# A change to a kernel

A Trainium2 kernel in raw Bass. Each change is traced through the code before it is run; then its result is given, and at the end why.

## The inputs

From the reference program:

~~~python
D_MODEL = 1024
BATCH = 1
SEQ = 256
DEPTH = 1
DEC_BATCH = 8
DEC_SEQ = 8
PAST_LEN = 2048
PAGE_SIZE = 128
LRU_WIDTH = D_MODEL
LRU_HEADS = 16
LRU_BLOCK = LRU_WIDTH // LRU_HEADS
LRU_C = 8.0
CONV_A_WIDTH = 4
SC_WIDTH = D_MODEL
CONV_B_WIDTH = 3
IN_WIDTH = 2 * LRU_WIDTH + 3 * SC_WIDTH + 2 * D_MODEL
N_EXPERTS = 32
TOP_K = 4
D_FF = D_MODEL
SWIGLU_LIMIT = 7.0
SWIGLU_ALPHA = 1.702
MOE_BLOCK = 128
LN_EPS = 1e-5
DEEPNORM_ALPHA = (2.0 * DEPTH) ** 0.25
DEEPNORM_BETA = (8.0 * DEPTH) ** -0.25
kernel_name = "hawk_shortconv_moe_deepnorm_step"
_drawn_inputs = setup_inputs
def setup_inputs(seed: int = 0) -> dict:
    key = jax.random.key(seed)
    ks = jax.random.split(key, 26)
    nrm = lambda k, shape, scale: scale * jax.random.normal(k, shape, jnp.float32)
    u = jax.random.uniform(ks[9], (DEPTH, LRU_WIDTH), jnp.float32, 0.9, 0.999)
    a0 = u ** (1.0 / LRU_C)
    lru_lambda = jnp.log(a0) - jnp.log1p(-a0)
    return {
        "x_prompt": nrm(ks[0], (BATCH, SEQ, D_MODEL), 1.0),
        "x_sample": nrm(ks[1], (DEC_BATCH, DEC_SEQ, D_MODEL), 1.0),
        "state_rglru_h": nrm(ks[2], (DEPTH, DEC_BATCH, LRU_WIDTH), 0.5),
        "state_rglru_conv": nrm(ks[3], (DEPTH, DEC_BATCH, CONV_A_WIDTH - 1, LRU_WIDTH), 1.0),
        "state_shortconv": nrm(ks[4], (DEPTH, DEC_BATCH, CONV_B_WIDTH - 1, SC_WIDTH), 1.0),
        "w_in": nrm(ks[5], (DEPTH, D_MODEL, IN_WIDTH), D_MODEL ** -0.5),
        "b_in": nrm(ks[6], (DEPTH, IN_WIDTH), 0.02),
        "conv_a_w": nrm(ks[7], (DEPTH, CONV_A_WIDTH, LRU_WIDTH), CONV_A_WIDTH ** -0.5),
        "conv_a_b": nrm(ks[8], (DEPTH, LRU_WIDTH), 0.02),
        "lru_wa": nrm(ks[10], (DEPTH, LRU_HEADS, LRU_BLOCK, LRU_BLOCK), LRU_BLOCK ** -0.5),
        "lru_ba": nrm(ks[11], (DEPTH, LRU_WIDTH), 0.02),
        "lru_wx": nrm(ks[12], (DEPTH, LRU_HEADS, LRU_BLOCK, LRU_BLOCK), LRU_BLOCK ** -0.5),
        "lru_bx": nrm(ks[13], (DEPTH, LRU_WIDTH), 0.02),
        "lru_lambda": lru_lambda,
        "conv_b_w": nrm(ks[14], (DEPTH, CONV_B_WIDTH, SC_WIDTH), CONV_B_WIDTH ** -0.5),
        "w_out": nrm(ks[15], (DEPTH, D_MODEL, D_MODEL), DEEPNORM_BETA * D_MODEL ** -0.5),
        "ln1_g": 1.0 + nrm(ks[16], (DEPTH, D_MODEL), 0.02),
        "ln1_b": nrm(ks[17], (DEPTH, D_MODEL), 0.02),
        "router_w": nrm(ks[18], (DEPTH, D_MODEL, N_EXPERTS), D_MODEL ** -0.5),
        "router_b": nrm(ks[19], (DEPTH, N_EXPERTS), 0.01),
        "w_gu": nrm(ks[20], (DEPTH, N_EXPERTS, D_MODEL, 2 * D_FF), D_MODEL ** -0.5),
        "b_gu": nrm(ks[21], (DEPTH, N_EXPERTS, 2 * D_FF), 0.02),
        "w_down": nrm(ks[22], (DEPTH, N_EXPERTS, D_FF, D_MODEL), DEEPNORM_BETA * D_FF ** -0.5),
        "b_down": nrm(ks[23], (DEPTH, N_EXPERTS, D_MODEL), 0.02),
        "ln2_g": 1.0 + nrm(ks[24], (DEPTH, D_MODEL), 0.02),
        "ln2_b": nrm(ks[25], (DEPTH, D_MODEL), 0.02),
    }
def setup_inputs(seed=0):
    import zlib
    import numpy as np
    out = dict(_drawn_inputs(seed))
    spreads = {}
    factors = {'lru_ba': 8.0,
     'lru_bx': 7.129,
     'router_b': 3.084,
     'b_gu': 8.0,
     'b_down': 6.379,
     'ln2_g': 2.85,
     'ln2_b': 2.807}
    for name, (base, spread) in spreads.items():
        noise = np.random.default_rng([zlib.crc32(name.encode()), seed]).standard_normal(out[name].shape)
        drawn = base * np.exp(spread * noise) if base else spread * noise
        out[name] = __import__('jax').numpy.asarray(drawn.astype(out[name].dtype))
    for name, factor in factors.items():
        out[name] = (out[name] * factor).astype(out[name].dtype)
    return out
~~~

## The kernel

This version passes the check below. Parts that the changes do not touch are left out, as marked.

~~~python
from contextlib import ExitStack
import concourse.bass as bass
from concourse import mybir
P = 128
D = 1024
KC = D // P
SEQ, DB, DS = 256, 8, 8
NS = DB * DS
T = SEQ + NS
TILES = [(0, P), (P, P), (2 * P, NS)]
IN_W = 7 * D
NP = 7 * KC
RING = 4
PB = 4
SLOTS, UNITS = 10, 6
WIDE = 4 * D
LOOP = 14
ALONE = (0, LOOP, LOOP + 2)
AHEAD = 3
NE, TOPK, FF = 32, 4, 1024
ROWS = 64
MAX_EXTRA = T * TOPK // ROWS
NB = (T + ROWS - 1) // ROWS
HALF = 512
ALPHA = 2.0 ** 0.25
EPS = 1e-5
LIMIT, SW_ALPHA = 7.0, 1.702
XA, GA, BG, CG, V, MA, MB = range(7)
ORDER = [XA, CG, V, GA, BG, MA, MB]
CAW, CAB, LBA, LBX, LAM, CBW, BIN = 0, 32, 40, 48, 56, 64, 88
NPRM = BIN + 7 * KC
ALU = mybir.AluOpType
ACT = mybir.ActivationFunctionType
AX_X = mybir.AxisListType.X
# ... lines 35 to 37 left out
U32 = mybir.dt.uint32
ds = bass.ds
XB, TB, CB = 2, 3, (4, 6, 4)
LAST_SUMS = ((1, 6), (0, 4), (2, 0))
T_ORDER = (2, 0, 1)
XT_BANK = {2: 5, 0: 0, 1: 2}
PREV, LIST = LOOP - 1, 24
class Chain:
    def __init__(self, eng, sem):
        self.eng, self.sem, self.n, self.off = eng, sem, 0, 0
    def __call__(self, ins):
        ins.then_inc(self.sem, 1)
        self.n += 1
        self.eng.wait_ge(self.sem, self.off + self.n)
def hybrid_layer(nc, x_prompt, x_sample, state_h, state_conv, state_sc, w_in, b_in, conv_a_w,
# ... lines 53 to 57 left out
    with ctx:
        def sb(name, shape, dt=F32):
            return ctx.enter_context(nc.sbuf_tensor(name, shape, dt))
        def sem(name):
            return ctx.enter_context(nc.semaphore(name))
        base = -(-nc.sbuf_base // 32) * 32
        size = (nc.sbuf_usable_end - base) // 32 * 32
        ctx.enter_context(nc.sbuf_tensor("arena", [P, size // 4], F32))
        slot = 4 * WIDE
        XT, X1 = SLOTS * slot, SLOTS * slot + 12 * D
        MID = X1 + 12 * D
        MID_SIZE = 10 * D
        at = [MID + MID_SIZE]
        def place(name, shape, offset, dt=F32):
            return nc.alloc_sbuf_tensor_at(name, shape, dt, offset=base + offset)
        def small_tile(name, shape, dt=F32):
            n = 4
            for d in shape[1:]:
                n *= d
            at[0] += -(-n // 32) * 32
            assert at[0] <= size, at[0] - size
            return place(name, shape, at[0] - -(-n // 32) * 32, dt)
# ... lines 80 to 86 left out
        def in_dsm(n):
            dat[0] += n
            assert dat[0] <= 2 * D
            return dsm[:, dat[0] - n:dat[0]]
# ... lines 91 to 109 left out
        xT = place("xT", [P, KC, T], MID)
# ... lines 111 to 113 left out
        posT4 = small_tile("posT4", [P, T], F32R)
        ident = small_tile("ident", [P, P])
        onehotT = small_tile("onehotT", [P, 2, T], F32R)
        upper = place("upper", [P, P], at[0] - 8 * T)
        ones = place("ones", [P, P], at[0] - 8 * T + 4 * P)
        rb = place("rb", [P, NE], at[0] - 8 * T + 8 * P)
        iota = small_tile("iota", [P, ROWS])[:, :]
        rw = small_tile("rw", [P, KC, NE])
        esel4 = place("esel4", [P, 2, 2, ROWS], at[0] - 4 * KC * NE, F32R)
        posm = small_tile("posm", [P, 3, NE])
        gate = small_tile("gate", [P, 3, NE])
        where4 = small_tile("where4", [P, 2, NE])
        row_at = small_tile("row_at", [P, NB + 1])
        shift = small_tile("shift", [P, NB + 1])[:, :]
        items = small_tile("items", [1, 2, LIST], I32)
# ... lines 129 to 131 left out
        small = small_tile("small", [P, 8])
        row_no = small_tile("row_no", [P, 1])
        PS = ctx.enter_context(nc.psum_tensor("PS", [P, 8, HALF], F32))
# ... lines 135 to 141 left out
        def halves(ap):
            return ap.rearrange("p (a n) -> p a n", a=2)
        def pr(t):
            return t[:, 0:SEQ]
        def sm(t):
            return t[:, SEQ:T].rearrange("p (b s) -> p b s", b=DB)
        mid = place("mid", [P, MID_SIZE // 4], MID)
        xg_sb, xgT_f = (mid[:, i * HALF:(i + 1) * HALF] for i in range(2))
        ys = place("ys", [P, 2, HALF], MID + 8 * HALF, F32R)
        def y_rows(a, low):
            first = ROWS * (a ^ low)
            return ys[first:first + ROWS, a, :]
# ... lines 154 to 161 left out
        pos4 = mid[:, 5 * HALF - 3 * P:5 * HALF].rearrange("p (t a h e) -> p t a h e", t=3, a=2, h=2)
        rat = [0]
        def route(n):
            rat[0] += n
            assert rat[0] <= D
            return x_tok[:, 2, rat[0] - n:rat[0]]
        lg = route(96).rearrange("p (t e) -> p t e", t=3)
        mask = route(96).rearrange("p (t e) -> p t e", t=3)
        cnt, ext, incl, excl = (route(32) for _ in range(4))
        top = route(24).rearrange("p (t k) -> p t k", t=3)
        idx = route(24).bitcast(U32).rearrange("p (t k) -> p t k", t=3)
        idf = route(24).rearrange("p (t k) -> p t k", t=3)
        ek = route(12).rearrange("p (t k) -> p t k", t=3)
        es = route(3)
        tab = route(64).rearrange("p (a e) -> p a e", a=2)
        hit, low = route(32), route(32)
        tabc = route(2)
        prf = route(12)
        oh4 = mid[:, 5 * HALF - 384:5 * HALF].rearrange("p (t k e) -> p t k e", t=3, k=TOPK)
        og4 = mid[:, 2 * HALF:2 * HALF + 384].rearrange("p (t k e) -> p t k e", t=3, k=TOPK)
        x_in = sem("x_in")
        prm_in, st_in, wab_in, misc_in, ln_in = (sem(n) for n in
                                                 ("prm_in", "st_in", "wab_in", "misc_in", "ln_in"))
        raw_in = [sem(f"raw_in{j}") for j in range(RING)]
        hi_ok, lo_ok = sem("hi_ok"), sem("lo_ok")
        wout_in = [sem(f"wout_in{j}") for j in range(4)]
# ... lines 188 to 190 left out
        const_ok, zero_ok, pool_own = sem("const_ok"), sem("zero_ok"), sem("pool_own")
# ... lines 192 to 199 left out
        wout_done, shifted = sem("wout_done"), sem("shifted")
        so_turned, so_ok = sem("so_turned"), sem("so_ok")
        var_ok, std_ok, x1_ok = sem("var_ok"), sem("std_ok"), sem("x1_ok")
        x1_turned, x1T_ok, lg_done, lg_taken = (sem(n) for n in ("x1_turned", "x1T_ok", "lg_done", "lg_taken"))
        top_ok, exp_ok = sem("top_ok"), sem("exp_ok")
        mask_ok, rank_done, gate_ok = sem("mask_ok"), sem("rank_done"), sem("gate_ok")
        pos_ok, pos_turned, posT_ok = sem("pos_ok"), sem("pos_turned"), sem("posT_ok")
        g4_ok, gate_turned, gT_ok = sem("g4_ok"), sem("gate_turned"), sem("gT_ok")
        tab_ok, tab_done, items_ok = sem("tab_ok"), sem("tab_done"), sem("items_ok")
        oh_ok = sem("oh_ok")
        xg_done, xg_ok, tx_done, xgT_ok = (sem(n) for n in ("xg_done", "xg_ok", "tx_done", "xgT_ok"))
        spread_done, ohT_ok = sem("spread_done"), sem("ohT_ok")
        used = sem("used")
# ... lines 213 to 217 left out
        dve_own, dve_end = sem("dve_own"), sem("dve_end")
# ... lines 219 to 223 left out
        def landed(n, it):
            twice = 2 if (n - UNITS * LOOP) % SLOTS < 2 else 1
            return it * (16 * twice) + 16 * (n // SLOTS + 1 + (n % SLOTS < 4))
        def rows_in(i):
            return i + 1 if i < LOOP + 2 else i + 2
        @block.sync
        def _(sp):
            def load_piece(q):
                if q >= RING:
                    sp.wait_ge(lo_ok, q - RING + 1)
                col = ORDER[q % 7] * D + (q // 7) * P
                sp.dma_start(raw[:, q % RING], win_v[:, :, col:col + P]).then_inc(raw_in[q % RING], 16)
            def rows_of_unit(n, e):
                u, e = n % UNITS, ds(n // UNITS, 1) if e is None else ds(e, 1)
                if u < 4:
                    return 2, w_gu[0, e, 2 * u * P:2 * (u + 1) * P, :].rearrange("a (p j) n -> p (a j) n", j=2)
                u -= 4
                return 4, w_down[0, e, 4 * u * P:4 * (u + 1) * P, :].rearrange("a (p j) n -> p (a j) n", j=4)
            def load_unit(n, e=None):
                k, src = rows_of_unit(n, e)
                sp.dma_start(ring[:, n % SLOTS, :].rearrange("p (j n) -> p j n", j=k), src)\
                  .then_inc(unit_in[n % SLOTS], 16)
            def load_half(n, j):
                sp.dma_start(ring[:, n, j * 2 * D:(j + 1) * 2 * D], rows_of_unit(n, None)[1][:, j, :])\
                  .then_inc(unit_in[n], 16)
            load_piece(0)
            sp.dma_start(x_tok[:, 0:2, :], x_prompt[0].rearrange("(t p) d -> p t d", p=P)).then_inc(x_in, 16)
            sp.dma_start(x_tok[0:NS, 2, :], x_sample.rearrange("b s d -> (b s) d")).then_inc(x_in, 16)
            load_piece(1)
            rows = 0
            for src, n in ((conv_a_w, 32), (conv_a_b, 8), (lru_ba, 8), (lru_bx, 8), (lru_lambda, 8), (conv_b_w, 24)):
                v = src[0] if n > 8 else src
                sp.dma_start(vrows[rows:rows + n, 0, :], v.rearrange("a (c p) -> (a c) p", p=P)).then_inc(prm_in, 16)
                rows += n
            sp.dma_start(vrows[0:7 * KC, 1, :], b_in.rearrange("a (c p) -> (a c) p", p=P)).then_inc(prm_in, 16)
# ... lines 259 to 268 left out
            for a in range(2):
                for h in range(2):
# ... lines 271 to 273 left out
                    sp.dma_start(bias_raw[rows, 2 * HALF:3 * HALF],
                                 b_down[0, :, a * HALF:(a + 1) * HALF]).then_inc(bias_in, 16)
            for q in range(4, NP):
                load_piece(q)
                if q % 4 == 3 and q < 7 + 4 * KC:
# ... lines 279 to 281 left out
                    load_half(k // 2, k % 2)
            sp.dma_start(rw[:, :, :], router_w[0].rearrange("(k p) e -> p k e", p=P)).then_inc(misc_in, 16)
            sp.dma_start(rb[:, :], router_b[0:1, :].to_broadcast([P, NE])).then_inc(misc_in, 16)
            sp.dma_start(ln_g, ln1_g[0:1, :].to_broadcast([P, D])).then_inc(ln_in, 16)
            for j in range(4):
                if j < 2:
# ... lines 288 to 292 left out
            load_unit(4)
            sp.dma_start(ln_b, ln1_b[0:1, :].to_broadcast([P, D])).then_inc(ln_in, 16)
            load_unit(6)
            sp.wait_ge(block_ok, KC + 1)
# ... lines 297 to 321 left out
            sp.wait_ge(used, n_more * (2 * UNITS) + (UNITS * NE - SLOTS + 1))
            sp.dma_start(ln2g, ln2_g[0:1, :].to_broadcast([P, D])).then_inc(ln2_in, 16)
            sp.dma_start(ln2b, ln2_b[0:1, :].to_broadcast([P, D])).then_inc(ln2_in, 16)
            for q, (t, _) in enumerate(LAST_SUMS):
                t0, n = TILES[t]
# ... lines 327 to 334 left out
        def _(pool):
            pool.memset(ident[:, :], 0.0).then_inc(pool_own, 1)
            pool.memset(upper[:, :], 1.0).then_inc(pool_own, 1)
            pool.memset(ones[:, :], 1.0).then_inc(const_ok, 1)
            pool.wait_ge(pool_own, 2)
            pool.affine_select(out=ident[:, :], in_=ident[:, :], compare_op=ALU.not_equal, fill=1.0,
                               base=0, pattern=[[-1, P]], channel_multiplier=1).then_inc(const_ok, 1)
            pool.affine_select(out=upper[:, :], in_=upper[:, :], compare_op=ALU.is_gt, fill=0.0,
                               base=0, pattern=[[1, P]], channel_multiplier=-1).then_inc(const_ok, 1)
            pool.memset(wab, 0.0).then_inc(zero_ok, 1)
            pool.iota(iota, pattern=[[1, ROWS]], base=0, channel_multiplier=0,
                      allow_small_or_imprecise_dtypes=True).then_inc(const_ok, 1)
            pool.iota(row_no[:, :], pattern=[[0, 1]], base=0, channel_multiplier=1,
                      allow_small_or_imprecise_dtypes=True).then_inc(const_ok, 1)
            for q, (t, _) in enumerate(LAST_SUMS[:2]):
                n = TILES[t][1]
                pool.wait_ge(scaled_ok, q + 1)
                pool.tensor_tensor(x1[0:n, t, :], x1[0:n, t, :], ln2g[0:n, :], ALU.mult).then_inc(pool_own, 1)
                pool.wait_ge(pool_own, q + 3)
                pool.tensor_tensor(x1[0:n, t, :], x1[0:n, t, :], ln2b[0:n, :], ALU.add).then_inc(out_ok, 1)
        @block.scalar
        def _(act):
            def split_high(q):
                act.wait_ge(raw_in[q % RING], 16 * (q // RING + 1))
                if q >= RING:
                    act.wait_ge(proj_done, q - RING + 1)
                act.activation(w_hi[:, q % RING], raw[:, q % RING], ACT.Copy).then_inc(hi_ok, 1)
# ... lines 362 to 410 left out
            def turned(q):
                t0, n = TILES[T_ORDER[q]]
                act.wait_ge(x1_turned, q + 1)
                b = XT_BANK[T_ORDER[q]]
                if n == P:
                    src = PS[:, b:b + 2, :].rearrange("p a (k m) -> p (a k) m", m=P)
                else:
                    src = PS[:, b, :].rearrange("p (k m) -> p k m", m=n)
                act.activation(xT[:, :, t0:t0 + n], src, ACT.Copy).then_inc(x1T_ok, 1)
            act.wait_ge(wout_done, 1)
            act.activation(x1[0:NS, 2, HALF:D], PS[64:64 + NS, 4, :], ACT.Copy).then_inc(shifted, 1)
            for q, t in enumerate(T_ORDER):
                n = TILES[t][1]
# ... lines 424 to 433 left out
            row = 0
            for dst, n in ((h_prompt[0], 1), (h_sample[0], 8), (conv_prompt[0, 0], 3),
                           (conv_sample[0].rearrange("b j d -> (b j) d"), 24), (sc_prompt[0, 0], 2),
                           (sc_sample[0].rearrange("b j d -> (b j) d"), 16)):
                act.dma_start(dst, so_rows[row:row + n, :]).then_inc(so_out, 16)
                row += n
            act.wait_ge(top_ok, 1)
            act.activation(ek, ek, ACT.Exp).then_inc(exp_ok, 1)
            def take_xg(count):
                act.wait_ge(xg_done, count)
                act.activation(xg_sb, PS[:, XB, :], ACT.Copy).then_inc(xg_ok, 1)
            def take_xgT(count):
                act.wait_ge(tx_done, count)
                act.activation(xgT_f, PS[:, TB, :], ACT.Copy).then_inc(xgT_ok, 1)
            take_xg(1)
            take_xgT(1)
# ... lines 450 to 488 left out
        def _(pe):
            mm = pe.matmul
            def keep_busy(n, bank):
                for _ in range(n):
                    mm(PS[:, bank, 0:P], ones[:, :], ones[:, :], start=True, stop=True)
            pe.wait_ge(const_ok, 1)
            keep_busy(24, 7)
            pe.wait_ge(const_ok, 5)
            pe.wait_ge(x_in, 32)
            for k in range(KC):
# ... lines 499 to 512 left out
            with pe.Fori(0, KC // PB) as g:
                for q in range(7 * PB):
# ... lines 515 to 524 left out
                    if j == 6:
# ... lines 526 to 528 left out
                        for a in range(2):
                            mm(PS[:, 6 + a, 0:T], wcur[:, a, :], xc, start=True, stop=True).then_inc(gates_done, 1)
            pe.wait_ge(proj_taken, KC + 7 * KC)
            def project(t, a, ks):
                t0, n = TILES[t]
                out = PS[64 * a:64 * a + n, 4, :] if t == 2 else PS[0:n, 2 * t + a, :]
                for k in ks:
                    last = mm(out, mixT[:, k, t0:t0 + n], slot_out[:, k // 2, k % 2, a * HALF:(a + 1) * HALF],
                              start=(k == 0), stop=(k == KC - 1))
                return last
# ... lines 539 to 551 left out
            def turn_x1(q):
                n = TILES[T_ORDER[q]][1]
                pe.wait_ge(x1_ok, q + 1)
                for k in range(KC):
                    b = XT_BANK[T_ORDER[q]] + (k * n) // HALF
                    o = (k * n) % HALF
                    last = pe.transpose(PS[:, b, o:o + n], x1[0:n, T_ORDER[q], k * P:(k + 1) * P], ident[0:n, 0:n])
                last.then_inc(x1_turned, 1)
            def logits(q):
                t = T_ORDER[q]
                t0, n = TILES[t]
                pe.wait_ge(x1T_ok, q + 1)
                for k in range(KC):
                    last = mm(PS[0:n, 4, t * NE:(t + 1) * NE], xT[:, k, t0:t0 + n], rw[:, k, :],
                              start=(k == 0), stop=(k == KC - 1))
                return last
            pe.wait_ge(misc_in, 32)
            turn_x1(0)
            turn_x1(1)
            pe.wait_ge(gates_taken, 2 + 2 * KC)
            for k in range(KC):
                last = pe.transpose(PS[0:54, 6 + k // 4, (k % 4) * P:(k % 4 + 1) * P], so[:, k, :], ident[:, :])
            last.then_inc(so_turned, 1)
            logits(0)
            logits(1)
            keep_busy(3, 1)
            turn_x1(2)
            keep_busy(2, 1)
            logits(2).then_inc(lg_done, 1)
            keep_busy(12, 1)
            pe.wait_ge(mask_ok, 1)
            for t in range(4):
                terms = [(ones, u) for u in range(min(t, 3))] + ([(upper, t)] if t < 3 else [])
                for q, (m, u) in enumerate(terms):
                    last = mm(PS[:, 5, t * NE:(t + 1) * NE], m[:, :], mask[:, u, :],
                              start=(q == 0), stop=(q == len(terms) - 1))
            last.then_inc(rank_done, 1)
            pe.wait_ge(so_ok, 1)
            def gather(count):
                pe.wait_ge(oh_ok, count)
                for t, (t0, n) in enumerate(TILES):
                    for a in range(2):
                        last = mm(PS[64 * a:64 * a + 64, XB, :], onehot[0:n, t, :],
                                  x1[0:n, t, a * HALF:(a + 1) * HALF], start=(t == 0), stop=(t == 2))
                last.then_inc(xg_done, 1)
            def turn_x(src, done):
                for v in range(2):
                    for j in range(2):
                        last = pe.transpose(PS[:, TB, (2 * v + j) * P:(2 * v + j + 1) * P],
                                            src[:, 2 * P * v + j:2 * P * (v + 1):2], ident[:, :])
                last.then_inc(done, 1)
            def turn_h(src, done):
                for j in range(4):
                    last = pe.transpose(PS[:, TB, j * P:(j + 1) * P], src[:, j:HALF:4], ident[:, :])
                last.then_inc(done, 1)
            def combine(t, par, bank):
                t0, n = TILES[t]
                for a in range(2):
                    last = mm(PS[0:n, bank + a, :], onehotT[:, par, t0:t0 + n], ys[:, a, :], start=True, stop=True)
                last.then_inc(c_done, 1)
            keep_busy(6, 1)
            gather(1)
            pe.wait_ge(g4_ok, 1)
            for t, (t0, n) in enumerate(TILES):
                last = pe.transpose(PS[:, 7, t0:t0 + n], gate4[0:n, t], ident[0:n, 0:n])
            last.then_inc(gate_turned, 1)
            pe.wait_ge(tab_ok, 1)
# ... lines 619 to 628 left out
            def unit(n, it):
                pe.wait_ge(unit_in[n % SLOTS], landed(n, it))
                return ring[:, n % SLOTS, :]
            def chosen(par):
                return esel4[:, par].rearrange("p a r -> p (a r)")
            def add_bias(par):
                for b in range(2):
                    mm(PS[:, b, :], chosen(par), bias4[:, b, :], start=True, stop=False)
            def gated_bias(t, bank):
                t0, n = TILES[t]
                for a in range(2):
                    rows = slice(64 * a, 64 * a + 64)
                    mm(PS[0:n, bank + a, :], gT_hi[rows, t0:t0 + n], bias4[rows, 2, :], start=True, stop=False)
                    last = mm(PS[0:n, bank + a, :], gT_lo[rows, t0:t0 + n], bias4[rows, 2, :], start=False, stop=True)
                last.then_inc(c_done, 1)
            def one_expert(i, it):
                s, n = i % 2, UNITS * i
                def sum_up(t):
                    if i == 0:
                        gated_bias(t, CB[t])
                    else:
                        combine(t, 1 - s, CB[t])
                pe.wait_ge(xgT_ok, 2 * it + rows_in(i))
                if i in ALONE:
                    add_bias(s)
                for u in range(4):
                    w = unit(n + u, it)
                    for j in range(2):
                        for b in range(2):
                            for a in range(2):
                                o = 2 * D * j + (2 * b + a) * HALF
                                last = mm(PS[64 * a:64 * a + 64, b, :], xgT[:, 2 * (u % 2) + j, u // 2, :],
                                          w[:, o:o + HALF], start=False, stop=(u == 3 and j == 1))
                    last.then_inc(used, 1)
                if i == 0:
                    pe.wait_ge(posT_ok, 1)
                mm(PS[:, TB, 0:T], chosen(s), posT4[:, :], start=True, stop=True).then_inc(spread_done, 1)
                if i > 0:
                    pe.wait_ge(ylo_ok, 2 * it + i)
# ... lines 668 to 679 left out
                if i + 1 < NE:
                    if i + 1 not in ALONE:
                        add_bias(1 - s)
                    pe.wait_ge(xg_ok, 2 * it + (rows_in(i) + 1))
                    pe.wait_ge(hT_ok, 2 * it + (i + 1))
                    turn_x(xg_sb, tx_done)
# ... lines 686 to 705 left out
            gather(2 * n_more + rows_in(LOOP + 2))
            pe.wait_ge(xg_ok, 2 * n_more + rows_in(LOOP + 2))
            turn_x(xg_sb, tx_done)
            for i in range(LOOP + 2, NE):
# ... lines 710 to 715 left out
        def _(dve):
            link = Chain(dve, dve_own)
            dve.memset(xa_p[:, 0:3], 0.0).then_inc(xa_free, 1)
            link(dve.memset(cv_p[:, 0:2], 0.0))
            def split_low(q):
                dve.wait_ge(hi_ok, q + 1)
                dve.tensor_tensor(w_lo[:, q % RING], raw[:, q % RING], w_hi[:, q % RING].bitcast(F32),
                                  ALU.subtract).then_inc(lo_ok, 1)
            split_low(0)
            for k in range(KC):
                dve.wait_ge(proj_taken, k + 1)
                dve.tensor_tensor(x_lo[:, k, :], PS[:, k % 6, 0:T], x_hi[:, k, :].bitcast(F32), ALU.subtract)\
                   .then_inc(xlo_ok, 1)
            split_low(1)
            dve.wait_ge(gates_taken, 1)
# ... lines 731 to 734 left out
            link(dve.tensor_scalar(q, lam, -1.0, None, ALU.mult))
            dve.tensor_tensor(ab, lam, q, ALU.max).then_inc(prm_ok, 1)
            link(dve.tensor_scalar(sp2, q, 0.0, None, ALU.max))
            split_low(2)
# ... lines 739 to 747 left out
            link(dve.scalar_tensor_tensor(out=q, in0=q, scalar=2.0, in1=sp2, op0=ALU.mult, op1=ALU.add))
            dve.tensor_scalar(sp2, q, 2.0, None, ALU.mult).then_inc(prm_ok, 1)
            dve.wait_ge(gates_taken, 2)
            dve.memset(small[:, :], 0.0).then_inc(block_ok, 1)
            def par(col, c):
                return prm[:, ds(c + col, 1)]
            def stt(out, in0, scalar, in1, op0, op1):
                return dve.scalar_tensor_tensor(out=out, in0=in0, scalar=scalar, in1=in1, op0=op0, op1=op1)
            dve.wait_ge(wab_in, 64)
            split_low(3)
            for c in range(KC):
                def ahead(j):
                    if 7 * c + j < NP:
                        split_low(7 * c + j)
                def taken(j):
                    dve.wait_ge(proj_taken, c * 7 + (KC + j))
                def state(lo, n):
                    return stT[:, ds(c, 1), lo:lo + n].rearrange("p a r -> p (a r)")
                def rows_of(lo, n):
                    return so[:, ds(c, 1), lo:lo + n].rearrange("p a r -> p (a r)")
                def by_seq(ap, j):
                    return ap.rearrange("p (b j) -> p b j", j=j)
# ... lines 770 to 828 left out
            def statistics(t, n, src, h):
                link(dve.bn_stats(stat[0:n, t, h, :], src[:, h, :]))
            def normalise(t, n, src, count, g, b):
                link(dve.bn_aggr(mv[0:n, t, 0:2], stat[0:n, t, :, :]))
                dve.tensor_scalar(mv[0:n, t, 2:3], mv[0:n, t, 1:2], (4 if count < 3 else 1) * EPS, None, ALU.add)\
                   .then_inc(var_ok, 1)
                dve.wait_ge(var_ok, count + 1)
                if b is not None:
                    stt(halves(x1[0:n, t, :]), src, mv[0:n, t, 0:1], halves(g[0:n, :]), ALU.subtract, ALU.mult)
                dve.wait_ge(std_ok, count + 1)
                v, r, w = (mv[0:n, t, k:k + 1] for k in (2, 4, 5))
                link(dve.reciprocal(r, mv[0:n, t, 3:4]))
                link(stt(w, r, v, r, ALU.mult, ALU.mult))
                link(dve.tensor_scalar(w, w, -0.5, 1.5, ALU.mult, ALU.add))
                link(dve.tensor_tensor(r, r, w, ALU.mult))
                if b is None:
                    return stt(mv[0:n, t, 6:7], mv[0:n, t, 0:1], -1.0, r, ALU.mult, ALU.mult)
                return stt(x1[0:n, t, :], x1[0:n, t, :], r, b[0:n, :], ALU.mult, ALU.add)
            dve.wait_ge(ln_in, 32)
            for q, t in enumerate(T_ORDER):
                n = TILES[t][1]
                for h in range(2):
                    dve.wait_ge(wout_done, 1 if t == 2 else 2 * t + 2 + h)
                    cols = slice(h * HALF, (h + 1) * HALF)
                    if t == 2 and h == 1:
                        dve.wait_ge(shifted, 1)
                        mixed = x1[0:n, t, cols]
                    else:
                        mixed = PS[0:n, 2 * t + h, :]
                    link(stt(x1[0:n, t, cols], x_tok[0:n, t, cols], 2 * ALPHA, mixed, ALU.mult, ALU.add))
                    statistics(t, n, halves(x1[0:n, t, :]), h)
                normalise(t, n, halves(x1[0:n, t, :]), q, ln_g, ln_b).then_inc(x1_ok, 1)
            dve.wait_ge(wout_done, 5)
            dve.memset(lg[:, 2, :], 0.0)
            dve.memset(items[0:1, :, :], 0.0).then_inc(zero_ok, 1)
            id4 = ident[:, :].rearrange("p (a h e) -> p a h e", a=2, h=2)
            dve.tensor_tensor(where4[:, :, :], id4[:, :, 0, :], id4[:, :, 1, :], ALU.add)
            link(dve.tensor_scalar(shift, iota[:, 0:NB + 1], float(ROWS), None, ALU.mult))
            for a in range(2):
                rows = slice(a * ROWS, (a + 1) * ROWS)
                dve.tensor_scalar(row_at[rows, :], shift[rows, :], row_no[rows, 0:1], float(-a * ROWS),
                                  ALU.add, ALU.add)
            dve.wait_ge(zero_ok, 2)
            dve.tensor_copy(items[0:1, 0, 0:3], iota[0:1, PREV:PREV + 3])
            dve.wait_ge(lg_done, 1)
            dve.wait_ge(misc_in, 32)
            dve.wait_ge(x1_ok, 3)
            dve.tensor_tensor(lg[:, 0:2, :], PS[:, 4, 0:2 * NE].rearrange("p (t e) -> p t e", t=2),
                              rb[:, :].unsqueeze(1).to_broadcast([P, 2, NE]), ALU.add)
            link(dve.tensor_copy(small[:, 0:1], ones[:, 0:1]))
            link(dve.tensor_tensor(lg[0:NS, 2, :], PS[0:NS, 4, 2 * NE:3 * NE], rb[0:NS, :], ALU.add))
            for t in range(3):
                last = dve.max(top[:, t, :], lg[:, t, :])
            link(last)
            for t in range(3):
                last = dve.max_index(idx[:, t, :], top[:, t, :], lg[:, t, :])
            link(last)
            dve.tensor_copy(idf, idx)
            dve.tensor_tensor(ek, top[:, :, 0:TOPK], top[:, :, 0:1].to_broadcast([P, 3, TOPK]), ALU.subtract)\
               .then_inc(top_ok, 1)
            dve.wait_ge(top_ok, 1)
            for t in range(3):
                last = dve.tensor_tensor(oh4[:, t], iota[:, 0:NE].unsqueeze(1).to_broadcast([P, TOPK, NE]),
                                         idf[:, t, 0:TOPK].unsqueeze(2).to_broadcast([P, TOPK, NE]), ALU.is_equal)
            link(last)
            link(dve.tensor_reduce(mask, oh4.rearrange("p t k e -> p t e k"), AX_X, ALU.add))
            dve.memset(mask[NS:P, 2, :], 0.0).then_inc(mask_ok, 1)
            dve.wait_ge(exp_ok, 1)
            link(dve.tensor_reduce(es, ek, AX_X, ALU.add))
            link(dve.reciprocal(es, es))
            link(dve.tensor_tensor(ek, ek, es.unsqueeze(2).to_broadcast([P, 3, TOPK]), ALU.mult))
            for t in range(3):
                last = dve.tensor_tensor(og4[:, t], oh4[:, t],
                                         ek[:, t, :].unsqueeze(2).to_broadcast([P, TOPK, NE]), ALU.mult)
            link(last)
            link(dve.tensor_reduce(gate[:, :, :], og4.rearrange("p t k e -> p t e k"), AX_X, ALU.add))
            dve.memset(gate[NS:P, 2, :], 0.0).then_inc(gate_ok, 1)
            dve.wait_ge(gate_ok, 1)
            dve.memset(pos4, 0.0)
            dve.wait_ge(rank_done, 1)
            dve.tensor_copy(cnt, PS[:, 5, 3 * NE:4 * NE])
            link(stt(posm[:, :, :], PS[:, 5, 0:3 * NE].rearrange("p (t e) -> p t e", t=3), 1.0, mask, ALU.add, ALU.mult))
            link(dve.tensor_scalar(posm[:, :, :], posm[:, :, :], -1.0, None, ALU.add))
            def pick(par, e, b=None):
                for t in range(3):
                    if b is None:
                        dve.tensor_scalar(onehot[:, t, :], iota, posm[:, t, e:e + 1], None, ALU.is_equal)
                    else:
                        dve.tensor_scalar(onehot[:, t, :], iota, shift[:, ds(b, 1)], posm[:, t, ds(e, 1)],
                                          ALU.add, ALU.is_equal)
                dve.tensor_copy(esel4[:, par], where4[:, :, ds(e, 1)].to_broadcast([P, 2, ROWS])).then_inc(oh_ok, 1)
            pick(0, 0)
            for h in range(2):
                last = dve.tensor_copy(pos4[:, :, h, 0, :], posm[:, :, :])
            last.then_inc(pos_ok, 1)
            dve.tensor_copy(gate4, gate[:, :, :].unsqueeze(2).to_broadcast([P, 3, 4, NE])).then_inc(g4_ok, 1)
            link(dve.tensor_scalar(ext, cnt, float(ROWS), None, ALU.is_gt))
            for b in range(2, NB):
                link(stt(ext, cnt, float(b * ROWS), ext, ALU.is_gt, ALU.add))
            link(dve.tensor_tensor_scan(incl, ones[:, 0:NE], ext, 0.0, ALU.mult, ALU.add))
            link(dve.tensor_tensor(excl, incl, ext, ALU.subtract))
            link(dve.tensor_scalar(low, excl, row_no[:, 0:1], None, ALU.is_le))
            link(stt(hit, incl, row_no[:, 0:1], low, ALU.is_gt, ALU.mult))
            dve.tensor_tensor(tab[:, 0, :], hit, iota[:, 0:NE], ALU.mult)
            link(stt(low, excl, row_no[:, 0:1], hit, ALU.subtract, ALU.mult))
            link(stt(tab[:, 1, :], hit, float(NB - 1), low, ALU.mult, ALU.add))
            dve.tensor_reduce(tabc, tab, AX_X, ALU.add).then_inc(tab_ok, 1)
            link(dve.tensor_scalar(prf[0:1, 0:10], iota[0:1, 0:20:2], incl[0:1, NE - 1:NE], None, ALU.is_lt))
            link(dve.tensor_reduce(prf[0:1, 10:11], prf[0:1, 0:10], AX_X, ALU.add))
            dve.tensor_scalar(pairs[0:1, 0:1], prf[0:1, 10:11], 1.0, None, ALU.add)
            dve.tensor_copy(pairs[0:1, 1:2], prf[0:1, 10:11])
            dve.wait_ge(tab_done, 1)
            dve.tensor_copy(items[0:1, 0, 3:LIST], PS[0:1, 5, 128:128 + LIST - 3])
            dve.tensor_scalar(items[0:1, 1, 3:LIST], PS[0:1, 5, 128 + NE:128 + NE + LIST - 3], -1.0, float(NB),
                              ALU.mult, ALU.add).then_inc(items_ok, 1)
            def add(t, e, count, bank):
                n = TILES[t][1]
                dve.wait_ge(c_done, count)
                return stt(halves(y_acc[0:n, t, :]), PS[0:n, bank:bank + 2, :], gate[0:n, t, ds(e, 1)],
                           halves(y_acc[0:n, t, :]), ALU.mult, ALU.add)
            def listed(i):
                return dve.value_load(items[0:1, 0, ds(i, 1)], min_val=0, max_val=NE - 1)
            def part(i):
                return dve.value_load(items[0:1, 1, ds(i, 1)], min_val=0, max_val=NB)
            def begin(t, count, bank):
                n = TILES[t][1]
                dve.wait_ge(c_done, count)
                return stt(halves(y_acc[0:n, t, :]), halves(x1[0:n, t, :]), ALPHA, PS[0:n, bank:bank + 2, :],
                           ALU.mult, ALU.add)
            def low_part(count):
                for a in range(2):
                    dve.wait_ge(yhi_ok, count * 2 + (a - 1))
                    last = dve.tensor_tensor(y_rows(a, 1), PS[64 * a:64 * a + 64, XB, :], y_rows(a, 0).bitcast(F32),
                                             ALU.subtract)
                last.then_inc(ylo_ok, 1)
            def one_expert(i, it, before, row, following):
# ... lines 965 to 971 left out
                if i + 1 < NE:
                    dve.wait_ge(xg_done, 2 * it + rows_in(i))
                    pick(1 - s, *following)
                dve.wait_ge(used, 2 * UNITS * it + (UNITS * i + 4))
                dve.tensor_scalar(gm, gm, LIMIT, None, ALU.min).then_inc(gm_ok, 1)
                link(dve.tensor_scalar(up, up, LIMIT, -LIMIT, ALU.min, ALU.max))
                dve.wait_ge(spread_done, 2 * it + (i + 1))
                dve.tensor_scalar(onehotT[:, s, :], PS[:, TB, 0:T], row, None, ALU.is_equal).then_inc(ohT_ok, 1)
                dve.wait_ge(th_ok, 2 * it + (i + 1))
                link(stt(th, th, 1.0, gm, ALU.add, ALU.mult))
                stt(th, up, 1.0, th, ALU.add, ALU.mult).then_inc(h_ok, 1)
                if i == 0:
                    dve.wait_ge(so_out, 96)
# ... lines 985 to 1012 left out
            for q, (t, bank) in enumerate(LAST_SUMS):
# ... lines 1014 to 1018 left out
                if q < 2:
                    normalise(t, n, y, q + 3, None, None).then_inc(spread_ok, 1)
                else:
                    normalise(t, n, y, q + 3, ln2g, ln2b).then_inc(last_ok, 1)
_INS = ["x_prompt", "x_sample", "state_rglru_h", "state_rglru_conv", "state_shortconv", "w_in", "b_in", "conv_a_w",
        "conv_a_b", "lru_wa", "lru_ba", "lru_wx", "lru_bx", "lru_lambda", "conv_b_w", "w_out", "ln1_g", "ln1_b",
        "router_w", "router_b", "w_gu", "b_gu", "w_down", "b_down", "ln2_g", "ln2_b"]
_OUTS = [(1, SEQ, D), (DB, DS, D), (1, 1, D), (1, 1, 3, D), (1, 1, 2, D), (1, DB, D), (1, DB, 3, D), (1, DB, 2, D)]
def kernel(**inputs):
# ... lines 1028 to 1033 left out
    for name in _INS:
        a = _np.ascontiguousarray(inputs[name])
        arrays[f"in_{name}"] = a
        args.append(nc.dram_tensor(f"in_{name}", a.shape, _mybir.dt.from_np(a.dtype), kind="ExternalInput").ap())
    for i, shape in enumerate(_OUTS):
        args.append(nc.dram_tensor(f"out_{i}", shape, _mybir.dt.float32, kind="ExternalOutput").ap())
# ... lines 1040 to 1043 left out
~~~

## The check

Each version is built for the chip and then run in the instruction-level simulator with its race detector on. The run must end, and the outputs must be finite and agree with the reference within bounds. A version can fail by a data race, a semaphore race, a deadlock, NaN or inf, wrong values, a read of memory that it has not written, or a refusal by the build. The simulator fills memory that was never written with NaN and refuses most reads of bytes that still belong to an earlier tile.

## Change 1, to the kernel above

~~~diff
--- before.py
+++ after.py
@@ -41,7 +41,9 @@
 LAST_SUMS = ((1, 6), (0, 4), (2, 0))
 T_ORDER = (2, 0, 1)
 XT_BANK = {2: 5, 0: 0, 1: 2}
+LG_BANK = {2: 4, 0: 5, 1: 0}
 PREV, LIST = LOOP - 1, 24
+LOWEST, HIGHEST = -3.0e38, 3.0e38
 class Chain:
     def __init__(self, eng, sem):
         self.eng, self.sem, self.n, self.off = eng, sem, 0, 0
@@ -117,6 +119,8 @@
         upper = place("upper", [P, P], at[0] - 8 * T)
         ones = place("ones", [P, P], at[0] - 8 * T + 4 * P)
         rb = place("rb", [P, NE], at[0] - 8 * T + 8 * P)
+        upper_r = place("upper_r", [P, P], at[0] - 8 * T + 8 * P + 4 * NE, F32R)
+        ones_r = place("ones_r", [P, P], at[0] - 8 * T + 12 * P + 4 * NE, F32R)
         iota = small_tile("iota", [P, ROWS])[:, :]
         rw = small_tile("rw", [P, KC, NE])
         esel4 = place("esel4", [P, 2, 2, ROWS], at[0] - 4 * KC * NE, F32R)
@@ -165,20 +169,19 @@
             rat[0] += n
             assert rat[0] <= D
             return x_tok[:, 2, rat[0] - n:rat[0]]
-        lg = route(96).rearrange("p (t e) -> p t e", t=3)
-        mask = route(96).rearrange("p (t e) -> p t e", t=3)
-        cnt, ext, incl, excl = (route(32) for _ in range(4))
+        lg = route(120).rearrange("p (t e) -> p t e", t=3)
+        left = route(120).rearrange("p (t e) -> p t e", t=3)
+        route(96)
+        mask = place("mask", [P, 3, NE], XT + 8 * D + 4 * (rat[0] - 96), F32R)
+        mask_f = mask[:, :, :].bitcast(F32)
+        ext, incl, excl = (route(32) for _ in range(3))
         top = route(24).rearrange("p (t k) -> p t k", t=3)
-        idx = route(24).bitcast(U32).rearrange("p (t k) -> p t k", t=3)
-        idf = route(24).rearrange("p (t k) -> p t k", t=3)
-        ek = route(12).rearrange("p (t k) -> p t k", t=3)
+        ek = route(96).rearrange("p (t e) -> p t e", t=3)
         es = route(3)
         tab = route(64).rearrange("p (a e) -> p a e", a=2)
         hit, low = route(32), route(32)
         tabc = route(2)
         prf = route(12)
-        oh4 = mid[:, 5 * HALF - 384:5 * HALF].rearrange("p (t k e) -> p t k e", t=3, k=TOPK)
-        og4 = mid[:, 2 * HALF:2 * HALF + 384].rearrange("p (t k e) -> p t k e", t=3, k=TOPK)
         x_in = sem("x_in")
         prm_in, st_in, wab_in, misc_in, ln_in = (sem(n) for n in
                                                  ("prm_in", "st_in", "wab_in", "misc_in", "ln_in"))
@@ -203,6 +206,7 @@
         x1_turned, x1T_ok, lg_done, lg_taken = (sem(n) for n in ("x1_turned", "x1T_ok", "lg_done", "lg_taken"))
         top_ok, exp_ok = sem("top_ok"), sem("exp_ok")
         mask_ok, rank_done, gate_ok = sem("mask_ok"), sem("rank_done"), sem("gate_ok")
+        consts_r, cnt_done = sem("consts_r"), sem("cnt_done")
         pos_ok, pos_turned, posT_ok = sem("pos_ok"), sem("pos_turned"), sem("posT_ok")
         g4_ok, gate_turned, gT_ok = sem("g4_ok"), sem("gate_turned"), sem("gT_ok")
         tab_ok, tab_done, items_ok = sem("tab_ok"), sem("tab_done"), sem("items_ok")
@@ -342,7 +346,7 @@
             pool.affine_select(out=upper[:, :], in_=upper[:, :], compare_op=ALU.is_gt, fill=0.0,
                                base=0, pattern=[[1, P]], channel_multiplier=-1).then_inc(const_ok, 1)
             pool.memset(wab, 0.0).then_inc(zero_ok, 1)
-            pool.iota(iota, pattern=[[1, ROWS]], base=0, channel_multiplier=0,
+            pool.iota(iota, pattern=[[1, ROWS]], base=1, channel_multiplier=0,
                       allow_small_or_imprecise_dtypes=True).then_inc(const_ok, 1)
             pool.iota(row_no[:, :], pattern=[[0, 1]], base=0, channel_multiplier=1,
                       allow_small_or_imprecise_dtypes=True).then_inc(const_ok, 1)
@@ -437,7 +441,7 @@
                            (sc_sample[0].rearrange("b j d -> (b j) d"), 16)):
                 act.dma_start(dst, so_rows[row:row + n, :]).then_inc(so_out, 16)
                 row += n
-            act.wait_ge(top_ok, 1)
+            act.wait_ge(top_ok, 3)
             act.activation(ek, ek, ACT.Exp).then_inc(exp_ok, 1)
             def take_xg(count):
                 act.wait_ge(xg_done, count)
@@ -560,10 +564,13 @@
             def logits(q):
                 t = T_ORDER[q]
                 t0, n = TILES[t]
+                out = PS[0:n, LG_BANK[t], t * NE:(t + 1) * NE]
+                mm(out, ones[0:1, 0:n], rb[0:1, :], start=True, stop=False)
+                if q == 2:
+                    keep_busy(2, 1)
                 pe.wait_ge(x1T_ok, q + 1)
                 for k in range(KC):
-                    last = mm(PS[0:n, 4, t * NE:(t + 1) * NE], xT[:, k, t0:t0 + n], rw[:, k, :],
-                              start=(k == 0), stop=(k == KC - 1))
+                    last = mm(out, xT[:, k, t0:t0 + n], rw[:, k, :], start=False, stop=(k == KC - 1))
                 return last
             pe.wait_ge(misc_in, 32)
             turn_x1(0)
@@ -572,20 +579,21 @@
             for k in range(KC):
                 last = pe.transpose(PS[0:54, 6 + k // 4, (k % 4) * P:(k % 4 + 1) * P], so[:, k, :], ident[:, :])
             last.then_inc(so_turned, 1)
-            logits(0)
-            logits(1)
+            logits(0).then_inc(lg_done, 1)
+            logits(1).then_inc(lg_done, 1)
             keep_busy(3, 1)
             turn_x1(2)
-            keep_busy(2, 1)
             logits(2).then_inc(lg_done, 1)
             keep_busy(12, 1)
             pe.wait_ge(mask_ok, 1)
-            for t in range(4):
-                terms = [(ones, u) for u in range(min(t, 3))] + ([(upper, t)] if t < 3 else [])
-                for q, (m, u) in enumerate(terms):
-                    last = mm(PS[:, 5, t * NE:(t + 1) * NE], m[:, :], mask[:, u, :],
-                              start=(q == 0), stop=(q == len(terms) - 1))
-            last.then_inc(rank_done, 1)
+            pe.wait_ge(consts_r, 1)
+            mm(PS[:, 5, 0:3 * NE], upper_r[:, :], mask[:, :, :].rearrange("p t e -> p (t e)"), start=True, stop=False)
+            mm(PS[:, 5, NE:3 * NE], ones_r[:, :], mask[:, 0:2, :].rearrange("p t e -> p (t e)"),
+               start=False, stop=False)
+            mm(PS[:, 5, 2 * NE:3 * NE], ones_r[:, :], mask[:, 0, :], start=False, stop=True).then_inc(rank_done, 1)
+            for t in range(3):
+                last = mm(PS[:, 4, 3 * NE:4 * NE], ones_r[:, :], mask[:, t, :], start=(t == 0), stop=(t == 2))
+            last.then_inc(cnt_done, 1)
             pe.wait_ge(so_ok, 1)
             def gather(count):
                 pe.wait_ge(oh_ok, count)
@@ -609,7 +617,7 @@
                 for a in range(2):
                     last = mm(PS[0:n, bank + a, :], onehotT[:, par, t0:t0 + n], ys[:, a, :], start=True, stop=True)
                 last.then_inc(c_done, 1)
-            keep_busy(6, 1)
+            keep_busy(3, 1)
             gather(1)
             pe.wait_ge(g4_ok, 1)
             for t, (t0, n) in enumerate(TILES):
@@ -648,9 +656,9 @@
                         gated_bias(t, CB[t])
                     else:
                         combine(t, 1 - s, CB[t])
-                pe.wait_ge(xgT_ok, 2 * it + rows_in(i))
                 if i in ALONE:
                     add_bias(s)
+                pe.wait_ge(xgT_ok, 2 * it + rows_in(i))
                 for u in range(4):
                     w = unit(n + u, it)
                     for j in range(2):
@@ -721,6 +729,9 @@
                 dve.wait_ge(hi_ok, q + 1)
                 dve.tensor_tensor(w_lo[:, q % RING], raw[:, q % RING], w_hi[:, q % RING].bitcast(F32),
                                   ALU.subtract).then_inc(lo_ok, 1)
+            dve.wait_ge(const_ok, 3)
+            dve.tensor_copy(upper_r[:, :], upper[:, :])
+            dve.tensor_copy(ones_r[:, :], ones[:, :]).then_inc(consts_r, 1)
             split_low(0)
             for k in range(KC):
                 dve.wait_ge(proj_taken, k + 1)
@@ -859,56 +870,39 @@
                     statistics(t, n, halves(x1[0:n, t, :]), h)
                 normalise(t, n, halves(x1[0:n, t, :]), q, ln_g, ln_b).then_inc(x1_ok, 1)
             dve.wait_ge(wout_done, 5)
-            dve.memset(lg[:, 2, :], 0.0)
+            dve.memset(lg[:, 2, 0:NE], 0.0)
+            dve.memset(lg[:, :, NE:], LOWEST)
             dve.memset(items[0:1, :, :], 0.0).then_inc(zero_ok, 1)
             id4 = ident[:, :].rearrange("p (a h e) -> p a h e", a=2, h=2)
             dve.tensor_tensor(where4[:, :, :], id4[:, :, 0, :], id4[:, :, 1, :], ALU.add)
-            link(dve.tensor_scalar(shift, iota[:, 0:NB + 1], float(ROWS), None, ALU.mult))
+            link(dve.tensor_scalar(shift, iota[:, 0:NB + 1], -1.0, float(ROWS), ALU.add, ALU.mult))
             for a in range(2):
                 rows = slice(a * ROWS, (a + 1) * ROWS)
-                dve.tensor_scalar(row_at[rows, :], shift[rows, :], row_no[rows, 0:1], float(-a * ROWS),
+                dve.tensor_scalar(row_at[rows, :], shift[rows, :], row_no[rows, 0:1], float(1 - a * ROWS),
                                   ALU.add, ALU.add)
             dve.wait_ge(zero_ok, 2)
-            dve.tensor_copy(items[0:1, 0, 0:3], iota[0:1, PREV:PREV + 3])
-            dve.wait_ge(lg_done, 1)
-            dve.wait_ge(misc_in, 32)
+            dve.tensor_copy(items[0:1, 0, 0:3], iota[0:1, PREV - 1:PREV + 2])
             dve.wait_ge(x1_ok, 3)
-            dve.tensor_tensor(lg[:, 0:2, :], PS[:, 4, 0:2 * NE].rearrange("p (t e) -> p t e", t=2),
-                              rb[:, :].unsqueeze(1).to_broadcast([P, 2, NE]), ALU.add)
-            link(dve.tensor_copy(small[:, 0:1], ones[:, 0:1]))
-            link(dve.tensor_tensor(lg[0:NS, 2, :], PS[0:NS, 4, 2 * NE:3 * NE], rb[0:NS, :], ALU.add))
-            for t in range(3):
-                last = dve.max(top[:, t, :], lg[:, t, :])
-            link(last)
-            for t in range(3):
-                last = dve.max_index(idx[:, t, :], top[:, t, :], lg[:, t, :])
-            link(last)
-            dve.tensor_copy(idf, idx)
-            dve.tensor_tensor(ek, top[:, :, 0:TOPK], top[:, :, 0:1].to_broadcast([P, 3, TOPK]), ALU.subtract)\
-               .then_inc(top_ok, 1)
-            dve.wait_ge(top_ok, 1)
-            for t in range(3):
-                last = dve.tensor_tensor(oh4[:, t], iota[:, 0:NE].unsqueeze(1).to_broadcast([P, TOPK, NE]),
-                                         idf[:, t, 0:TOPK].unsqueeze(2).to_broadcast([P, TOPK, NE]), ALU.is_equal)
-            link(last)
-            link(dve.tensor_reduce(mask, oh4.rearrange("p t k e -> p t e k"), AX_X, ALU.add))
-            dve.memset(mask[NS:P, 2, :], 0.0).then_inc(mask_ok, 1)
+            for q, t in enumerate(T_ORDER):
+                n = TILES[t][1]
+                dve.wait_ge(lg_done, q + 1)
+                link(dve.tensor_copy(lg[0:n, t, 0:NE], PS[0:n, LG_BANK[t], t * NE:(t + 1) * NE]))
+                link(dve.max(top[:, t, :], lg[:, t, 0:NE]))
+                dve.tensor_scalar(ek[:, t, :], lg[:, t, 0:NE], top[:, t, 0:1], None, ALU.subtract).then_inc(top_ok, 1)
+                link(dve.memset(top[:, t, TOPK:], LOWEST))
+                link(dve.match_replace(left[:, t, :], top[:, t, :], lg[:, t, :], HIGHEST))
+                last = dve.tensor_tensor(mask[:, t, :], left[:, t, 0:NE], lg[:, t, 0:NE], ALU.is_gt)
+                if t == 2:
+                    link(last)
+                    link(dve.memset(mask_f[NS:P, 2, :], 0.0))
+            last.then_inc(mask_ok, 1)
+            dve.memset(pos4, 0.0)
+            dve.wait_ge(mask_ok, 1)
             dve.wait_ge(exp_ok, 1)
+            link(dve.tensor_tensor(ek, ek, mask_f, ALU.mult))
             link(dve.tensor_reduce(es, ek, AX_X, ALU.add))
-            link(dve.reciprocal(es, es))
-            link(dve.tensor_tensor(ek, ek, es.unsqueeze(2).to_broadcast([P, 3, TOPK]), ALU.mult))
-            for t in range(3):
-                last = dve.tensor_tensor(og4[:, t], oh4[:, t],
-                                         ek[:, t, :].unsqueeze(2).to_broadcast([P, TOPK, NE]), ALU.mult)
-            link(last)
-            link(dve.tensor_reduce(gate[:, :, :], og4.rearrange("p t k e -> p t e k"), AX_X, ALU.add))
-            dve.memset(gate[NS:P, 2, :], 0.0).then_inc(gate_ok, 1)
-            dve.wait_ge(gate_ok, 1)
-            dve.memset(pos4, 0.0)
             dve.wait_ge(rank_done, 1)
-            dve.tensor_copy(cnt, PS[:, 5, 3 * NE:4 * NE])
-            link(stt(posm[:, :, :], PS[:, 5, 0:3 * NE].rearrange("p (t e) -> p t e", t=3), 1.0, mask, ALU.add, ALU.mult))
-            link(dve.tensor_scalar(posm[:, :, :], posm[:, :, :], -1.0, None, ALU.add))
+            link(stt(posm[:, :, :], PS[:, 5, 0:3 * NE].rearrange("p (t e) -> p t e", t=3), 1.0, mask_f, ALU.add, ALU.mult))
             def pick(par, e, b=None):
                 for t in range(3):
                     if b is None:
@@ -921,7 +915,13 @@
             for h in range(2):
                 last = dve.tensor_copy(pos4[:, :, h, 0, :], posm[:, :, :])
             last.then_inc(pos_ok, 1)
+            link(dve.tensor_scalar(es, es, 1.0, None, ALU.max))
+            link(dve.reciprocal(es, es))
+            dve.tensor_tensor(gate[:, :, :], ek, es.unsqueeze(2).to_broadcast([P, 3, NE]), ALU.mult).then_inc(gate_ok, 1)
+            dve.wait_ge(gate_ok, 1)
             dve.tensor_copy(gate4, gate[:, :, :].unsqueeze(2).to_broadcast([P, 3, 4, NE])).then_inc(g4_ok, 1)
+            dve.wait_ge(cnt_done, 1)
+            cnt = PS[:, 4, 3 * NE:4 * NE]
             link(dve.tensor_scalar(ext, cnt, float(ROWS), None, ALU.is_gt))
             for b in range(2, NB):
                 link(stt(ext, cnt, float(b * ROWS), ext, ALU.is_gt, ALU.add))
@@ -933,12 +933,12 @@
             link(stt(low, excl, row_no[:, 0:1], hit, ALU.subtract, ALU.mult))
             link(stt(tab[:, 1, :], hit, float(NB - 1), low, ALU.mult, ALU.add))
             dve.tensor_reduce(tabc, tab, AX_X, ALU.add).then_inc(tab_ok, 1)
-            link(dve.tensor_scalar(prf[0:1, 0:10], iota[0:1, 0:20:2], incl[0:1, NE - 1:NE], None, ALU.is_lt))
+            link(dve.tensor_scalar(prf[0:1, 0:10], iota[0:1, 0:20:2], incl[0:1, NE - 1:NE], None, ALU.is_le))
             link(dve.tensor_reduce(prf[0:1, 10:11], prf[0:1, 0:10], AX_X, ALU.add))
             dve.tensor_scalar(pairs[0:1, 0:1], prf[0:1, 10:11], 1.0, None, ALU.add)
             dve.tensor_copy(pairs[0:1, 1:2], prf[0:1, 10:11])
             dve.wait_ge(tab_done, 1)
-            dve.tensor_copy(items[0:1, 0, 3:LIST], PS[0:1, 5, 128:128 + LIST - 3])
+            dve.tensor_scalar(items[0:1, 0, 3:LIST], PS[0:1, 5, 128:128 + LIST - 3], -1.0, 0.0, ALU.add, ALU.max)
             dve.tensor_scalar(items[0:1, 1, 3:LIST], PS[0:1, 5, 128 + NE:128 + NE + LIST - 3], -1.0, float(NB),
                               ALU.mult, ALU.add).then_inc(items_ok, 1)
             def add(t, e, count, bank):
~~~

### Trace

1. Hunks in order.
   - `LG_BANK`, `LOWEST`, `HIGHEST` are new constants.
   - `upper_r` and `ones_r` (F32R) are placed inside the bytes of `onehotT`.
   - The `route` layout in `x_tok[:, 2]` changes: `lg` and `left` get 40 columns per tile, `mask` becomes F32R with a view `mask_f`, and `cnt`, `idx`, `idf`, `oh4`, `og4` go.
   - Semaphores `consts_r` and `cnt_done` are added.
   - `iota` starts at 1.
   - ACT waits `top_ok` 3.
   - PE: the router bias becomes a K=1 matmul; logits go to banks 4, 5, 0; rank goes to bank 5 and count to bank 4 as F32R matmuls; `keep_busy` calls move or shrink; `add_bias` comes before the `xgT_ok` wait.
   - DVE: early F32R copies, a per-tile top-4 by `match_replace`, 1-based positions, gates computed after `pick`, and the table adjusted for `iota`.

2. Space. `onehotT` takes 8T = 2560 bytes. `upper` ends at 512, `ones` at 1024, `rb` at 1152, `upper_r` at 1664, `ones_r` at 2176, so all fit. `onehotT` is first written after `spread_done`, which PE raises behind the count matmuls in its own order. Route total: 120+120+96+96+24+96+3+64+64+2+12 = 697, below 1024. `mask` sits at `XT + 8*D + 4*240`; `rat[0]` is 336 there, so 240 is the reserved start, provided `x_tok` begins at `XT`. That line is left out, though `XT, X1 = SLOTS*slot, SLOTS*slot + 12*D` leaves exactly three rows of 4D bytes.

3. Who writes the new constants before use? DVE does `wait_ge(const_ok, 3)`. Pool's increments come in the order `ones`, `ident`, `upper`, and each Q7 core is FIFO with completion joined over all cores, so 3 covers both sources. Before these increments Pool waits only for its own `pool_own`, so DVE cannot stall for ever. PE waits `consts_r` 1, raised by the second copy on FIFO DVE.

4. Logits banks. Does an early bias matmul hit a bank still being read?
   - q=0: bank 4 held the projection of tile 2. DVE's reads and ACT's `shifted` precede `x1_ok` 1, which `turn_x1(0)` waits for.
   - q=1: bank 5 held tile 2's transposes. `logits(0)` already waited `x1T_ok` 1, so ACT has finished.
   - q=2: bank 0 held tile 0's transposes; `logits(1)` waited `x1T_ok` 2. ACT may then be reading banks 2 and 3, and DVE banks 4 or 5, so neither meets bank 0.
   - `keep_busy` writes bank 1, whose ACT read also ended by `x1T_ok` 2.

   The bias matmul has start=True and writes every output column, so later start=False matmuls add. `rb` has landed through `misc_in` 32 on PE, and DVE no longer reads it.

5. Top-4. For t = 2, 0, 1 DVE waits `lg_done` 1, 2, 3, each incremented once per `logits`. `max` fills 8 values; columns 4..7 become `LOWEST`; `match_replace` puts `HIGHEST` at the four best logits and at padding. `left > lg` over 32 columns gives 1 exactly there. Padding is set for all tiles by `memset(lg[:, :, NE:])`, and rows 64..127 of tile 2 by the zero memset, both before the `zero_ok` wait. `mask_f[NS:P, 2]` is zeroed and linked during the first trip. The final `last`, for t=1, carries `mask_ok`; tile 0's mask operation precedes it on FIFO DVE.

6. Is the F32 memset into F32R bytes a refusal? PE reads those rows through `mask` as F32R. Zero is exact, so values are safe. The Trainium skill does not say whether the builder insists that every producer of an F32R operand writes F32R. This remains a build risk that cannot be settled here. The other F32R producers, the `is_gt`, `upper_r` and `ones_r` outputs, write that dtype directly.

7. Rank. Bank 5, start=True, columns 0:96 gets upper times the masks. The second matmul adds m0 to 32:64 and m1 to 64:96; the third adds m0 to 64:96. These are the required prefix sums. The third matmul, the last of the group in bank 5, has stop=True; on hardware, the PSUM page of the Trainium skill states, `last_mm` has no observable effect. The count sums three tiles into bank 4, 96:128; its bit clear harms nothing, since tile 2's logits were copied before `mask_ok`.

8. `cnt` is now read from PSUM bank 4. Could PE rewrite bank 4 meanwhile? After `cnt_done` the printed work uses banks 1, 2 and 7, then `wait_ge(tab_ok, 1)`. `tab_ok` follows every `ext` operation on DVE, so the `gated_bias` of tile 0 in bank 4 comes later. Each `ext` operation has only one PSUM tensor input.

9. Values with 1-based numbers. `posm = (rank+1)*mask`, 0 for none.
   - `iota` 1..64 matches ranks 0..63; `shift = (iota-1)*64` gives 0, 64, ..., 320.
   - `row_at` for partition 64 with a=1: 0+64+1-64 = 1, and never 0, so unselected tokens do not match. Part NB starts at 321, above the maximum 320.
   - `tab` holds e+1; subtracting 1 and taking max 0 restores e, and an empty row gives 0.
   - `prf`: 1,3,..,19 `is_le` equals 0,2,..,18 `is_lt`.
   - `items[0:3]`: `iota[12]` is 13, which is `PREV`.

   Any use of `iota` in left-out lines cannot be checked.

10. Gates. ACT's Exp waits three `top_ok` increments; DVE multiplies by the mask after `exp_ok`. The maximum contributes exp(0), about 1, so `max(es, 1)` leaves real rows essentially unchanged and turns the zero sum of the padding rows into 1. No inf arises, and those gates are 0. `gate_ok` is waited for before `gate4`.

11. `memset(pos4, 0.0)` now comes earlier and covers the tail of `xT`. DVE has waited `lg_done` 3, on the last matmul reading `xT`, and matmuls complete in program order. The `pos4` copies follow several linked operations.

12. `add_bias` before `xgT_ok` for i = 0, 14, 16. It reads `esel4`, ordered by `oh_ok` in the preceding `gather`, and writes banks 0 and 1. For i=0, tile 1's logits in bank 0 were read before `mask_ok`. For 16, the printed code does `wait_ge(xg_ok, ...)` and `turn_x` first; the earlier expert's use of banks 0 and 1 should end before its transposed h, but those lines are partly left out. The writer of `bias4` is also left out; the move only exposes a writer acting between ACT's adjacent `take_xg` and `take_xgT`.

13. Removed `small[:, 0:1]` copy: no printed line reads `small`; its readers, if any, are left out. Removed waits go with removed reads: `misc_in` with `rb`, DVE's `top_ok` 1 with `idf`, and the old `gate_ok` with the `og4` block.

14. Weighing. No printed line yields a fault. The riskiest new accesses are `cnt` read from bank 4, closed by `tab_ok`, and the bias matmul in bank 5, closed by `x1T_ok` 1. What remains is the F32 memset under an F32R operand, a possible refusal, and the unseen users of `small` and `iota`. The forecast is a pass.

Verdict before the run: it passes the check (chance of passing: 80 in 100).

### Result

The version passed the check. It also gave the right result on a Trainium2 chip.

## Why change 1 passed

A near version failed with a data race:

~~~text
PsumBankConflict: PSUM bank conflict (core 0): DVE READ(PS) and the earlier PE WRITE(PS) both use PSUM bank 5, partitions 0-31, and nothing orders them: the earlier instruction is PE instruction #1548 and engine DVE is only synchronized with PE instructions through #1545.
Prior Instruction I-2964 :  PE Matmult out=[dt.float32@PS_set+2656:[[4096, 128], [1, 32]]] in=[dt.float32r@mask_92_set+64:[[96, 128], [1, 32]], dt.float32r@ones_r_72_set:[[128, 128], [1, 128]]] start_tensor_calc=False stop_tensor_calc=True tile_size=(128, 128) tile_position=(0, 0)  update:S[cnt_done]++1
[cut]
~~~

From that version to this one:

~~~diff
--- before.py
+++ after.py
@@ -593,5 +593,5 @@
             mm(PS[:, 5, 2 * NE:3 * NE], ones_r[:, :], mask[:, 0, :], start=False, stop=True).then_inc(rank_done, 1)
             for t in range(3):
-                last = mm(PS[:, 5, 3 * NE:4 * NE], ones_r[:, :], mask[:, t, :], start=(t == 0), stop=(t == 2))
+                last = mm(PS[:, 4, 3 * NE:4 * NE], ones_r[:, :], mask[:, t, :], start=(t == 0), stop=(t == 2))
             last.then_inc(cnt_done, 1)
             pe.wait_ge(so_ok, 1)
@@ -922,5 +922,5 @@
             dve.tensor_copy(gate4, gate[:, :, :].unsqueeze(2).to_broadcast([P, 3, 4, NE])).then_inc(g4_ok, 1)
             dve.wait_ge(cnt_done, 1)
-            cnt = PS[:, 5, 3 * NE:4 * NE]
+            cnt = PS[:, 4, 3 * NE:4 * NE]
             link(dve.tensor_scalar(ext, cnt, float(ROWS), None, ALU.is_gt))
             for b in range(2, NB):
~~~

The fragile place is the split rank release. `rank_done` now fires on the third rank matmul in bank 5, while three count matmuls still follow on PE. Of the semaphores that these matmuls raise, DVE waits only for `rank_done` before the `stt` into `posm` reads bank 5, columns 0:96, so the counts may run beside that read. They are safe because `mm(PS[:, 4, 3 * NE:4 * NE], ones_r[:, :], ...)` puts them in another bank, and `cnt` is read there after `cnt_done`.

The near version kept the counts in bank 5. PS offset 2656 is 5*512+96, exactly the count columns; source offset 64 marks t=2. DVE was synchronized through #1545, and #1548 is three matmuls later, so DVE had waited for `rank_done` but not yet for `cnt_done`. The message does not name the reader, but between those two waits DVE's only printed read of PSUM is the `posm` `stt`. Disjoint columns do not help: the Trainium skill's PSUM page makes the unit bank and 32-partition quadrant, as the message does.

In the kernel before the change, `rank_done` followed all four groups, counts included, which protected the same bank. Bank 4 is free of readers by then: tile 2's logits are copied before `mask_ok`, which PE awaits. Later printed PE writes to bank 4 come after `wait_ge(tab_ok, 1)`, behind the `ext` reads. The near version on a chip: not run.

The trace in hindsight. Steps 7 and 8 decided it: they put the counts in bank 4, show tile 2's logits already copied, and close the later `cnt` read by `tab_ok`. The risk that the near version exposes was missed: no step sets DVE's read of the ranks, released by `rank_done`, against the count matmuls still running, so choosing bank 4 was never named as the protection.

The pass settles step 6's doubt that the build might refuse the F32 memset under an F32R operand. Steps 9, 12 and 13 rested partly on left-out lines (other uses of `iota`, the earlier expert's bank use, the writer of `bias4`, readers of `small`); the pass shows no fault there without showing those lines.

To carry over. When a completion increment moves to an earlier matmul of a sequence, check that the matmuls after it stay out of the PSUM bank and quadrants that the released engine reads, disjoint columns included.
